# Reordering the layer-norm statistics tail across TensorE, ScalarE and VectorE: mean broadcast, its copy, first centering and the last square sums

A Trainium2 kernel in raw Bass, reviewed for correctness before it was run.

## The reference

~~~python
import jax, jax.numpy as jnp
from jax import lax
import numpy as np
D_MODEL = 1024
BATCH = 1
SEQ = 512
DEPTH = 2
N_META = 16
MIX_WIDTH = D_MODEL
POOL_WIDTH = MIX_WIDTH // 2
POOL_GROUPS = 4
POOL_GROUP_DIM = POOL_WIDTH // POOL_GROUPS
POOL_WINDOWS = (2, 4, 8, 16)
GLA_WIDTH = MIX_WIDTH - POOL_WIDTH
GLA_HEADS = 4
GLA_KEY_WIDTH = GLA_WIDTH // 2
GLA_DK = GLA_KEY_WIDTH // GLA_HEADS
GLA_DV = GLA_WIDTH // GLA_HEADS
GLA_GATE_RANK = 16
GLA_GATE_TEMP = 16.0
GLA_CHUNK = 64
GLA_PAD = GLA_CHUNK - N_META
D_FF = 2816
IN_PROJ_COLS = POOL_WIDTH + 2 * GLA_KEY_WIDTH + 2 * GLA_WIDTH + GLA_GATE_RANK
DEEPNORM_ALPHA = (2.0 * DEPTH) ** 0.25
DEEPNORM_BETA = (8.0 * DEPTH) ** -0.25
LN_EPS = 1e-5
RMS_EPS = 1e-6
kernel_name = "hymba_pool_gla_macaron_deepnorm"
def layer_norm(x, g, b):
    xf = x.astype(jnp.float32)
    mu = jnp.mean(xf, axis=-1, keepdims=True)
    var = jnp.mean(jnp.square(xf - mu), axis=-1, keepdims=True)
    y = (xf - mu) * lax.rsqrt(var + LN_EPS)
    return (y * g.astype(jnp.float32) + b.astype(jnp.float32)).astype(x.dtype)
def swiglu(x, w_gate, w_up, w_down):
    return (jax.nn.silu(x @ w_gate) * (x @ w_up)) @ w_down
def pool_mixer(u, w_pool, pool_scale):
    B_, T, _ = u.shape
    uf = u.astype(jnp.float32)
    cs = jnp.cumsum(uf, axis=1)
    t = jnp.arange(T)
    outs = []
    for gi, w in enumerate(POOL_WINDOWS):
        sl = slice(gi * POOL_GROUP_DIM, (gi + 1) * POOL_GROUP_DIM)
        c = cs[..., sl]
        shifted = jnp.pad(c, ((0, 0), (w, 0), (0, 0)))[:, :T]
        cnt = jnp.minimum(t + 1, w).astype(jnp.float32)
        mean = (c - shifted) / cnt[None, :, None]
        outs.append(mean - uf[..., sl])
    p = jnp.stack(outs, axis=2).astype(u.dtype)
    p = jnp.einsum('btgc,gcd->btgd', p, w_pool).reshape(B_, T, POOL_WIDTH)
    return p * pool_scale
def gla_chunked(q, k, v, log_a):
    B_, H, Tp, dk = q.shape
    dv = v.shape[-1]
    n = Tp // GLA_CHUNK
    def chunks(z):
        return jnp.moveaxis(z.reshape(B_, H, n, GLA_CHUNK, z.shape[-1]), 2, 0)
    mask = jnp.tril(jnp.ones((GLA_CHUNK, GLA_CHUNK), dtype=bool))[:, :, None]
    def step(S, xs):
        qc, kc, vc, gc = xs
        b = jnp.cumsum(gc, axis=2)
        o_inter = jnp.einsum('bhid,bhde->bhie', qc * jnp.exp(b), S)
        diff = b[:, :, :, None, :] - b[:, :, None, :, :]
        decay = jnp.where(mask, jnp.exp(jnp.where(mask, diff, 0.0)), 0.0)
        A = jnp.einsum('bhid,bhjd,bhijd->bhij', qc, kc, decay)
        o_intra = jnp.einsum('bhij,bhje->bhie', A, vc)
        b_last = b[:, :, -1:, :]
        S_new = S * jnp.exp(b_last[:, :, 0, :])[..., None] + jnp.einsum(
            'bhjd,bhje->bhde', kc * jnp.exp(b_last - b), vc)
        return S_new, o_inter + o_intra
    S0 = jnp.zeros((B_, H, dk, dv), jnp.float32)
    _, o = lax.scan(step, S0, (chunks(q), chunks(k), chunks(v), chunks(log_a)))
    return jnp.moveaxis(o, 0, 2).reshape(B_, H, Tp, dv)
def gla_mixer(q, k, v, r, g_lr, w_gate_up, b_gate, gla_norm_g):
    B_, T, _ = q.shape
    log_a = jax.nn.log_sigmoid((g_lr @ w_gate_up + b_gate).astype(jnp.float32)) / GLA_GATE_TEMP
    def heads(z, d):
        z = z.astype(jnp.float32).reshape(B_, T, GLA_HEADS, d).transpose(0, 2, 1, 3)
        return jnp.pad(z, ((0, 0), (0, 0), (GLA_PAD, 0), (0, 0)))
    qh = heads(q, GLA_DK) * (GLA_DK ** -0.5)
    kh = heads(k, GLA_DK)
    vh = heads(v, GLA_DV)
    gh = heads(log_a, GLA_DK)
    o = gla_chunked(qh, kh, vh, gh)[:, :, GLA_PAD:]
    o = o.transpose(0, 2, 1, 3)
    o = o * lax.rsqrt(jnp.mean(jnp.square(o), axis=-1, keepdims=True) + RMS_EPS)
    o = o.reshape(B_, T, GLA_WIDTH) * gla_norm_g.astype(jnp.float32)
    return (o * jax.nn.silu(r.astype(jnp.float32))).astype(q.dtype)
def setup_inputs(seed: int = 0) -> dict:
    key = jax.random.key(seed)
    ks = jax.random.split(key, 24)
    f32 = jnp.float32
    def nrm(k, shape, scale):
        return jax.random.normal(k, shape, f32) * scale
    L = DEPTH
    return {
        "x": nrm(ks[0], (BATCH, SEQ, D_MODEL), 1.0),
        "meta_tokens": nrm(ks[1], (N_META, D_MODEL), 1.0),
        "ffn1_w_gate": nrm(ks[2], (L, D_MODEL, D_FF), D_MODEL ** -0.5),
        "ffn1_w_up": nrm(ks[3], (L, D_MODEL, D_FF), D_MODEL ** -0.5),
        "ffn1_w_down": nrm(ks[4], (L, D_FF, D_MODEL), DEEPNORM_BETA * D_FF ** -0.5),
        "ln1_g": 1.0 + nrm(ks[5], (L, D_MODEL), 0.02),
        "ln1_b": nrm(ks[6], (L, D_MODEL), 0.02),
        "w_in": nrm(ks[7], (L, D_MODEL, IN_PROJ_COLS), D_MODEL ** -0.5),
        "w_gate_up": nrm(ks[8], (L, GLA_GATE_RANK, GLA_KEY_WIDTH), GLA_GATE_RANK ** -0.5),
        "b_gate": nrm(ks[9], (L, GLA_KEY_WIDTH), 0.1),
        "w_pool": nrm(ks[10], (L, POOL_GROUPS, POOL_GROUP_DIM, POOL_GROUP_DIM), POOL_GROUP_DIM ** -0.5),
        "pool_scale": 1.0 + nrm(ks[11], (L, POOL_WIDTH), 0.1),
        "gla_norm_g": 1.0 + nrm(ks[12], (L, GLA_WIDTH), 0.02),
        "w_out": nrm(ks[13], (L, MIX_WIDTH, D_MODEL), DEEPNORM_BETA * MIX_WIDTH ** -0.5),
        "ln2_g": 1.0 + nrm(ks[14], (L, D_MODEL), 0.02),
        "ln2_b": nrm(ks[15], (L, D_MODEL), 0.02),
        "ffn2_w_gate": nrm(ks[16], (L, D_MODEL, D_FF), D_MODEL ** -0.5),
        "ffn2_w_up": nrm(ks[17], (L, D_MODEL, D_FF), D_MODEL ** -0.5),
        "ffn2_w_down": nrm(ks[18], (L, D_FF, D_MODEL), DEEPNORM_BETA * D_FF ** -0.5),
        "ln3_g": 1.0 + nrm(ks[19], (L, D_MODEL), 0.02),
        "ln3_b": nrm(ks[20], (L, D_MODEL), 0.02),
    }
def reference(x, meta_tokens, ffn1_w_gate, ffn1_w_up, ffn1_w_down, ln1_g, ln1_b,
              w_in, w_gate_up, b_gate, w_pool, pool_scale, gla_norm_g, w_out,
              ln2_g, ln2_b, ffn2_w_gate, ffn2_w_up, ffn2_w_down, ln3_g, ln3_b):
    B_ = x.shape[0]
    meta = jnp.broadcast_to(meta_tokens[None].astype(x.dtype), (B_, N_META, D_MODEL))
    h = jnp.concatenate([meta, x], axis=1)
    a = DEEPNORM_ALPHA
    s0 = POOL_WIDTH
    s1 = s0 + GLA_KEY_WIDTH
    s2 = s1 + GLA_KEY_WIDTH
    s3 = s2 + GLA_WIDTH
    s4 = s3 + GLA_WIDTH
    for l in range(DEPTH):
        h = layer_norm(a * h + 0.5 * swiglu(h, ffn1_w_gate[l], ffn1_w_up[l], ffn1_w_down[l]),
                       ln1_g[l], ln1_b[l])
        z = h @ w_in[l]
        u_pool = z[..., :s0]
        q, k, v, r, g_lr = z[..., s0:s1], z[..., s1:s2], z[..., s2:s3], z[..., s3:s4], z[..., s4:]
        y_pool = pool_mixer(u_pool, w_pool[l], pool_scale[l])
        y_gla = gla_mixer(q, k, v, r, g_lr, w_gate_up[l], b_gate[l], gla_norm_g[l])
        y = jnp.concatenate([y_pool, y_gla], axis=-1) @ w_out[l]
        h = layer_norm(a * h + y, ln2_g[l], ln2_b[l])
        h = layer_norm(a * h + 0.5 * swiglu(h, ffn2_w_gate[l], ffn2_w_up[l], ffn2_w_down[l]),
                       ln3_g[l], ln3_b[l])
    return h[:, N_META:]
_drawn_inputs = setup_inputs
def setup_inputs(seed=0):
    import zlib
    import numpy as np
    out = dict(_drawn_inputs(seed))
    spreads = {}
    factors = {'b_gate': 6.077, 'gla_norm_g': 8.0}
    for name, (base, spread) in spreads.items():
        noise = np.random.default_rng([zlib.crc32(name.encode()), seed]).standard_normal(out[name].shape)
        drawn = base * np.exp(spread * noise) if base else spread * noise
        out[name] = __import__('jax').numpy.asarray(drawn.astype(out[name].dtype))
    for name, factor in factors.items():
        out[name] = (out[name] * factor).astype(out[name].dtype)
    return out
~~~

## The kernel before

This version passed the check below.

Parts that the change does not touch are left out, as marked.

~~~python
import itertools
from contextlib import ExitStack
import concourse.bass as bass
from concourse import mybir
F32 = mybir.dt.float32
F32R = mybir.dt.float32r
I32 = mybir.dt.int32
ALU = mybir.AluOpType
ACT = mybir.ActivationFunctionType
P = 128
D = 1024
SEQ = 512
DEPTH = 2
META = 16
T = SEQ + META
HALF = T // 2
KC = D // P
FF = 2816
MT = FF // P
PHASES = ((0, 6), (6, 6), (12, 6), (18, 4))
POOL_W = 512
GROUPS = 4
KEY_W = 256
HEADS = 4
DK = 64
DV = 128
RANK = 16
GATE_TEMP = 16.0
WINDOWS = (2, 4, 8, 16)
ALPHA = (2.0 * DEPTH) ** 0.25
DVE_CENTERS = 4
QUARTERS = 4
RMS_ROWS = HEADS * QUARTERS
LN_EPS = 1e-5
RMS_EPS = 1e-6
SLOTS = 4
RAWS = 2
TILES = 8
PIECE = TILES * P
CH = 128
NCH = SEQ // CH
TAIL = NCH * CH
LEVELS = (64, 32, 16, 8, 4, 2, 1)
CLASSIC = 3
BAND = 4
THIRDS = 3
BLOCK = BAND * P
FAST_DOWNS = len(PHASES) - 1
PAIRS = KC // 2
# ... lines 50 to 57 left out
FAST_ORDER = fast_order()
FAST = len(FAST_ORDER)
LAST_DOWN = 2 * CLASSIC + 2 * FAST
FFN_PIECES = LAST_DOWN + PAIRS
MIX_IN = 16
MIX_OUT = 8
LAYER_PIECES = 2 * FFN_PIECES + MIX_IN + MIX_OUT
IN_TILES = (4, 5, 6, 7, 8, 9, 10, 11, 0, 1, 2, 3, 12, 13, 14, 15)
C_LN = 0
C_BG = 48
C_PS = 50
C_GN = 54
C_WP = 64
C_GU = C_WP + GROUPS * P
C_GL = C_GU + KEY_W
C_ALL = C_GL + KC * RANK
S_ORDER = (1, 3, 2, 4)
V_ORDER = (3, 1, 2, 4)
GROUPS_ORDER = ([("q", 0), ("q", 1), ("k", 0), ("k", 1)] + [("v", h) for h in range(4)]
# ... lines 77 to 134 left out
NEGATED = list(itertools.accumulate(dma_adds(i) for i in range(DEPTH * LAYER_PIECES)))
LOADED = {}
USED_LAST = {}
# ... lines 138 to 156 left out
FIRST_TILES = ((0, 1), (1, 2), (2, 4), (4, 6), (6, 8))
START_ORDER = (("w", 0), ("x", 0), ("w", 1), ("x", 1), ("w", 2), ("x", 2), ("x", 3), ("w", 3), ("x", 4), ("x", 5),
# ... lines 159 to 163 left out
ALL = (0, HALF, 2)
OWN = (META, SEQ, 1)
# ... lines 166 to 169 left out
def build(nc, x_t, stream, params, out_t):
    ctx = ExitStack()
    with ctx:
        def sb(name, shape, dt=F32, where=ctx):
            return where.enter_context(nc.sbuf_tensor(name, shape, dt))
        def sem(name):
            return ctx.enter_context(nc.semaphore(name))
# ... lines 177 to 181 left out
        X = sb("X", [P, KC, T])
# ... lines 183 to 207 left out
        with ExitStack() as s1:
# ... lines 209 to 211 left out
            mean = sb("mean", [P, T], F32, s1)
            xhat = sb("xhat", [P, 2, T], F32, s1)
        with ExitStack() as s0:
            raw_first = sb("raw_first", [P, SLOTS, PIECE], F32, s0)
# ... lines 216 to 254 left out
        PS = [ctx.enter_context(nc.psum_tensor(f"PS{i}", [P, 2, 512], F32)) for i in range(4)]
# ... lines 256 to 259 left out
        def halves(ap, span=ALL):
            return ap[:, span[0]:T].rearrange("p (a b) -> p a b", a=span[2])
        def part(i, span, p):
            return PS[i][:, p, 0:halved(span)[1]]
        def tokens(span, p):
# ... lines 265 to 271 left out
        names = """par_loaded consts consts_dve masks raw_hi raw_neg piece_done out_stored setup row_sync
            silu_done prod_done h_hi_done h_lo_done down_evac
            resid_done sq_done s1_done s2_done mean_acc msq_acc mean_sq_done var_done std_done rstd_done mean_done
            mean_copied mean_spread rstd_spread pool_centered
            rank_hi_done rank_lo_done acc_first resid_first s1_first sq_first s2_first mean_first mean_first_copied centered_first
            rstd_first xhat_first x_hi_first
            centered xhat_done x_hi_done x_full_done x_lo_done warm_done
# ... lines 279 to 286 left out
        S = {n: sem(n) for n in names}
# ... lines 288 to 293 left out
        LN_PER = 3
# ... lines 295 to 311 left out
        def _(sp):
# ... lines 313 to 319 left out
            for n in range(SLOTS, DEPTH * LAYER_PIECES):
# ... lines 321 to 328 left out
                if buffer_of(n) < RAWS:
                    part = slice(0, width(n))
                    sp.dma_start(raw[:, buffer_of(n), part], stream[n // RAWS, n % RAWS, :, part])\
                        .then_inc(raw_full[buffer_of(n)], 16)
                else:
# ... lines 334 to 345 left out
        def _(pool):
            def add_raw(n):
                slot = n % SLOTS
                part = slice(0, PIECE) if kind_of(n) == "added" else high_half(n)
                to = slice(0, PIECE) if kind_of(n) == "added" else high_place(n)
                pool.wait_ge(S["raw_neg"], negated(n))
                pool.dma_start(w_lo[:, slot, to], stream[n // RAWS, n % RAWS, :, part],
                               accum_op=ALU.add).then_inc(lo_added[slot], 16)
            def split(n):
# ... lines 355 to 385 left out
            for n in range(SLOTS, DEPTH * LAYER_PIECES):
# ... lines 387 to 390 left out
                else:
                    split(n)
            pool.wait_ge(S["mean_first_copied"], DEPTH * LN_PER)
            pool.wait_ge(S["mean_copied"], DEPTH * LN_PER)
            for k in range(DVE_CENTERS, KC):
                nc.gpsimd.tensor_tensor(X[:, k, META:T], X[:, k, META:T], mean[:, META:T],
                                        ALU.subtract).then_inc(S["pool_centered"], 1)
        @block.tensor
        def _(pe):
# ... lines 400 to 516 left out
            def ffn(l, f, span):
                F22, FP = l * 44 + 22 * f, first_piece(l, f)
                LN = l * LN_PER + 2 * f
# ... lines 520 to 541 left out
                def last_down(mo, ks):
                    for k in ks:
                        pe.wait_ge(S["h_lo_done"], F22 + m0 + k + 1)
                        for o, tok in matmul_parts(mo % 4, span):
                            x = tile_products(o, tok, (LAST_DOWN + mo // 2) % SLOTS, nm * (mo % 2) + k, k, h_hi, h_lo,
                                              k == 0, k == nm - 1)
                    return x
                wait_piece(pe, FP + LAST_DOWN)
                pe.wait_ge(S["silu_done"], F22 + MT - 1)
                last_down(0, range(nm - 1))
                pe.wait_ge(S["prod_done"], F22 + MT - 1)
                last_down(1, range(nm - 1))
                last_down(0, [nm - 1]).then_inc(S["last_acc"], 1)
                last_down(1, [nm - 1]).then_inc(S["piece_done"], 1)
                for mo in range(2, KC):
                    wait_piece(pe, FP + LAST_DOWN + mo // 2)
                    if mo < 4:
                        pe.wait_ge(S["silu_done" if mo % 2 == 0 else "prod_done"], F22 + MT)
                    else:
                        pe.wait_ge(S["resid_done"], LN * KC + (mo - 3))
                    if mo == KC - 1:
                        last_product(mo % 4, (LAST_DOWN + mo // 2) % SLOTS, h_hi, h_lo, nm, nm, span)
                        break
                    last_down(mo, range(nm)).then_inc(S["last_acc" if mo % 2 == 0 else "piece_done"], 1)
            def ln_stats(LN, span):
                n_tok, blocks = stat_blocks(span)
                def columns(bank, sums, p):
                    for c in range(p * blocks // 2, (p + 1) * blocks // 2):
                        tok = slice(span[0] + c * n_tok, span[0] + (c + 1) * n_tok)
                        m = nc.tensor.matmul(PS[0][0:n_tok, bank, c:c + 1], sums[:, tok], ones_mean[:, 0:1],
                                             start=True, stop=True)
                    return m
                def spread_mean(p):
                    return nc.tensor.matmul(part(1, span, p), ones_mean[:, :], sum_x[:, tokens(span, p)],
                                            start=True, stop=True)
                def spread_rstd(p):
                    for i in range(blocks // 2):
                        c = p * blocks // 2 + i
                        m = nc.tensor.matmul(PS[3][:, p, i * n_tok:(i + 1) * n_tok],
                                             col_rstd[0:n_tok, c:c + 1].to_broadcast([n_tok, P]), ident[0:n_tok, 0:n_tok],
                                             start=True, stop=True)
                    return m
                pe.wait_ge(S["masks"], 1)
                pe.wait_ge(S["consts_dve"], 1)
                pe.wait_ge(S["resid_first"], LN + 1)
                pe.wait_ge(S["s1_first"], LN + 1)
                columns(0, sum_x, 0)
                pe.wait_ge(S["s2_first"], LN + 1)
                columns(1, sum_sq, 0)
                spread_mean(0).then_inc(S["mean_first"], 1)
                pe.wait_ge(S["s1_done"], LN * 7 + 7)
                columns(0, sum_x, 1).then_inc(S["mean_acc"], 1)
                pe.wait_ge(S["s2_done"], LN * 7 + 7)
                columns(1, sum_sq, 1).then_inc(S["msq_acc"], 1)
                pe.wait_ge(S["resid_done"], LN * KC + KC)
                spread_mean(1).then_inc(S["mean_spread"], 1)
                pe.wait_ge(S["rstd_done"], LN + 1)
                spread_rstd(0).then_inc(S["rstd_first"], 1)
                spread_rstd(1).then_inc(S["rstd_spread"], 1)
            def group_free(l, idx):
                kind, n = GROUPS_ORDER[idx]
                at = {"q": ("qkv_evac", 8, n), "k": ("qkv_evac", 8, 2 + n), "v": ("qkv_evac", 8, 4 + n),
                      "u": ("u_evac", 4, n), "w": ("w_evac", 4, n), "r": ("sr_evac", 4, n),
                      "p": ("wop_evac", 8, n)}.get(kind)
                if kind == "g":
                    pe.wait_ge(S["resid_done"], l * 24 + (8 + n + 1))
                else:
                    pe.wait_ge(S[at[0]], l * at[1] + (at[2] + 1))
            def mixer(l, span):
                FP = l * LAYER_PIECES + FFN_PIECES
                LN = l * LN_PER + 1
                pe.wait_ge(S["par_loaded"], l * 16 + 16)
                pe.wait_ge(S["rank_lo_done"], l + 1)
                for k in range(KC):
                    chunk_products(LN, k, 2, FP)
                    for half in range(2):
                        for x in (x_hi, x_lo):
                            m = nc.tensor.matmul(PS[2][0:2 * RANK, half, 0:HALF], w_rank[:, k, :],
                                                 x[:, k, half * HALF:(half + 1) * HALF],
                                                 start=k == 0 and x is x_hi, stop=k == KC - 1 and x is x_lo)
                m.then_inc(S["glr_acc"], 1)
                pieces = [2]
                def project(idx, span=ALL, small=()):
                    wait_piece(pe, FP + pieces[0])
                    group_free(l, idx - 2)
                    parts = product_parts(idx % 2, pieces[0] % 4, x_hi, x_lo, KC, span=span)
                    beside(iter(small), parts, 2 * span[2]).then_inc(S["piece_done"], 1)
                    pieces[0] += 1
                def beside(small, parts, every):
                    for i, m in enumerate(parts):
                        if i % every == every - 1:
                            next(small, None)
                    for _ in small:
                        pass
                    return m
                def pool_product(idx, g):
                    pe.wait_ge(S["pool_done"], l * 4 + (g + 1))
                    group_free(l, idx - 2)
                    for half in range(2):
                        m = nc.tensor.matmul(PS[idx % 2][:, half, 0:HALF], par[:, C_WP + g * P:C_WP + (g + 1) * P],
                                             ft[:, g % 2, half * HALF:(half + 1) * HALF], start=True, stop=True)
                    m.then_inc(S["pw_acc"], 1)
                def gate_logits():
                    pe.wait_ge(S["glr_done"], l + 1)
# ... lines 646 to 757 left out
                def spread_rms(h):
# ... lines 759 to 768 left out
                    m.then_inc(S["rms_spread"], 1)
                def out_free(idx, mo, part):
                    if mo % 2 == 0:
                        wait_piece(pe, FP + MIX_IN + part * 4 + mo // 2)
                    group_free(l, idx - 2)
                def pool_part(mo, small=()):
# ... lines 775 to 856 left out
        def _(act):
# ... lines 858 to 902 left out
            def ffn(l, f, span):
                FP = first_piece(l, f)
# ... lines 905 to 970 left out
                        hidden_high(l, f, was_a, span)
                    elif was == "down" and kind == "up":
                        act.wait_ge(S["piece_done"], fast_piece(l, f, i))
                        hidden_high(l, f, sum(PHASES[was_a]), span)
                    if follows:
                        sum_high(l, f, i + 1, 3)
                        sum_high(l, f, i + 1, 4)
                act.wait_ge(S["c12_done"], fast_index(l, f, FAST))
                silu_of(bank_set(FAST - 1), layout)
                whole_high(last + 2)
                hidden_high(l, f, MT - 1, span)
                whole_high(last + 3)
                if f == 0:
                    act.wait_ge(S["par_loaded"], l * 16 + 16)
                    nc.scalar.activation(w_rank[:, :, 0:RANK], rank_weights(), ACT.Copy).then_inc(S["rank_hi_done"], 1)
                squares(l, 2 * f, last + PAIRS - SLOTS - l * LAYER_PIECES, 2, span)
            def high(l, n):
                if n >= LAYER_PIECES and type(l) is int and l == DEPTH - 1:
                    return
                act.wait_ge(S["piece_done"], l * LAYER_PIECES + (n - SLOTS + 1))
                wait_raw(act, l * LAYER_PIECES + n)
                nc.scalar.activation(w_hi[:, n % SLOTS, :], raw[:, n % RAWS, :], ACT.Copy).then_inc(S["raw_hi"], 1)
                if dma_adds(l * LAYER_PIECES + n):
                    negative(l * LAYER_PIECES + n, slice(0, PIECE), raw[:, n % RAWS, :])
            def squares(l, r, n, per_piece, span):
                LN = l * LN_PER + r
                act.wait_ge(S["consts_dve"], 1)
                nc.scalar.activation(warm[:, 1:2], warm[:, 0:1], ACT.Sqrt).then_inc(S["warm_done"], 1)
                for k in range(KC):
                    if k == KC - 1:
                        act.wait_ge(S["resid_first"], LN + 1)
                        act.wait_ge(S["s2_done"], LN * 7 + (k - 2))
                        tok = tokens(span, 0)
                        nc.scalar.activation(sq[:, k % 2, tok], X[:, k, tok], ACT.Square).then_inc(S["sq_first"], 1)
                        tok = tokens(span, 1)
                    else:
                        tok = slice(span[0], T)
                    act.wait_ge(S["resid_done"], LN * KC + (k + 1))
                    if 2 <= k < KC - 1:
                        act.wait_ge(S["s2_done"], LN * 7 + max(k - 2, 1))
                    nc.scalar.activation(sq[:, k % 2, tok], X[:, k, tok], ACT.Square).then_inc(S["sq_done"], 1)
                    if (k + 1) % per_piece == 0 and k < KC - 1:
                        high(l, n + SLOTS)
                        n += 1
            def norm(l, r, n, span, final=False):
                LN = l * LN_PER + r
                act.wait_ge(S["par_loaded"], l * 16 + 16)
                def copy_mean(p):
                    return nc.scalar.activation(mean[:, tokens(span, p)], part(1, span, p), ACT.Copy)
                act.wait_ge(S["mean_first"], LN + 1)
                copy_mean(0).then_inc(S["mean_first_copied"], 1)
                act.wait_ge(S["var_done"], LN + 1)
                n_tok, blocks = stat_blocks(span)
                nc.scalar.activation(col_std[0:n_tok, 0:blocks], col_var[0:n_tok, 0:blocks], ACT.Sqrt)\
                    .then_inc(S["std_done"], 1)
                act.wait_ge(S["mean_spread"], LN + 1)
                copy_mean(1).then_inc(S["mean_copied"], 1)
                g = C_LN + 16 * r
                def affine(out, k, tok):
                    normed = X[:, k, tok] if final else xhat[:, k % 2, tok]
                    return nc.scalar.activation(out[:, k, tok], normed, ACT.Identity, bias=par[:, g + 8 + k:g + 9 + k],
                                                scale=par[:, g + k:g + k + 1])
                for k in range(KC):
                    tok = slice(span[0], T)
                    if k == 0:
                        act.wait_ge(S["xhat_first"], LN + 1)
                        if not final:
                            affine(x_hi, 0, tokens(span, 0)).then_inc(S["x_hi_first"], 1)
                            tok = tokens(span, 1)
                    act.wait_ge(S["xhat_done"], LN * KC + (k + 1))
                    if not final:
                        affine(x_hi, k, tok).then_inc(S["x_hi_done"], 1)
                    affine(X, k, slice(span[0], T)).then_inc(S["x_full_done"], 1)
                    if k == 0:
                        high(l, n + SLOTS)
            def mixer(l, span):
                def evac(idx, out, scale=1.0):
                    wait_stream(act, l, idx)
                    nc.scalar.activation(halves(out), pair(idx % 2), ACT.Copy, scale=scale).then_inc(S["qkv_evac"], 1)
                def exp_of(i):
                    act.wait_ge(S["arg_done"], l * 8 + (i + 2))
                    e = ex[:, 2 * (i % 2):2 * (i % 2) + 2, :] if LEVELS[i] <= META // 2 else \
                        ex[:, 2 * (i % 2):2 * (i % 2) + 2, 0:SEQ]
                    nc.scalar.activation(e, e, ACT.Exp, scale=1.0 / GATE_TEMP).then_inc(S["exp_done"], 1)
                def v_to_tokens(h):
                    act.wait_ge(S["vtr_acc"], l * 4 + (h + 1))
                    nc.scalar.activation(v_tok[:, h, :, :].rearrange("p c d -> p (c d)"), PS[3][:, 1, :],
                                         ACT.Copy).then_inc(S["v_tok_done"], 1)
                def k_to_tokens(t):
                    act.wait_ge(S["ktr_acc"], l * 2 + (t + 1))
                    nc.scalar.activation(kd_tok[:, t, :, :].rearrange("p c d -> p (c d)"), PS[3][:, 1, :],
                                         ACT.Copy).then_inc(S["kd_tok_done"], 1)
                n0 = FFN_PIECES + SLOTS
                evac(0, qk[:, 0, :], DK ** -0.5)
                evac(1, qk[:, 1, :], DK ** -0.5)
                high(l, n0)
                high(l, n0 + 1)
                evac(2, qk[:, 2, :])
                high(l, n0 + 2)
                nc.scalar.preload_act_table(ACT.Exp)
                for t in range(2):
                    act.wait_ge(S["z_acc"], l * 2 + (t + 1))
                    nc.scalar.activation(halves(bcum[:, t, :]), pair(2 + t), ACT.Identity,
                                         bias=par[:, C_BG + t:C_BG + t + 1]).then_inc(S["zb_done"], 1)
                act.wait_ge(S["abs_done"], l + 1)
# ... lines 1076 to 1148 left out
            def layer(l, span):
# ... lines 1150 to 1153 left out
                ffn(l, 1, span)
                norm(l, 2, LAYER_PIECES - 1, span, final=span == OWN)
            for l in range(DEPTH - 1):
                layer(l, ALL)
# ... lines 1158 to 1161 left out
        def _(dve):
            V = nc.vector
# ... lines 1164 to 1276 left out
            def gate_low(n):
                part = low_half(n)
                dve.wait_ge(S["raw_hi"], n - SLOTS + 1)
                V.tensor_tensor(w_lo[:, n % SLOTS, part], raw_halves(n)[0], w_hi[:, n % SLOTS, part].bitcast(F32),
                                ALU.subtract).then_inc(lo_done[n % SLOTS], 1)
            def sum_low(l, f, i, j):
# ... lines 1283 to 1335 left out
                        h_low(l, f, 1, span)
                        h_low(l, f, 2, span)
                    elif was == "up" and kind == "up":
                        h_low(l, f, was_a, span)
                    elif was == "down" and kind == "up":
                        h_low(l, f, sum(PHASES[was_a]), span)
                    dve.wait_ge(S["p3_acc"], i_all + 1)
                    dve.wait_ge(S["u2_copied"], i_all + 1)
                    V.tensor_tensor(PS[ps][:, 1, 0:n], PS[ps][:, 1, 0:n], u2_copy[:, 0:n],
                                    ALU.add).then_inc(S["c12_done"], 1)
                    if i == 0:
                        t_low(l, f, 1, span)
                    elif was == "up" and kind == "up":
                        t_low(l, f, was_a, span)
                    if follows:
                        sum_low(l, f, i + 1, 3)
                        sum_low(l, f, i + 1, 4)
                fast_prod(l, f, MT - 1, bank_set(FAST - 1), span)
                hidden_low(l, f, MT - 1, span)
                if f == 0:
                    dve.wait_ge(S["par_loaded"], l * 16 + 16)
                    dve.wait_ge(S["rank_hi_done"], l + 1)
                    V.tensor_tensor(w_rank[:, :, RANK:2 * RANK], rank_weights(),
                                    w_rank[:, :, 0:RANK].bitcast(F32), ALU.subtract).then_inc(S["rank_lo_done"], 1)
                def ready(mo):
                    if mo % 2 == 0:
                        return "last_acc", (2 * l + f) * PAIRS + mo // 2 + 1
                    return "piece_done", FP + LAST_DOWN + mo // 2 + 1
                resid(l * LN_PER + 2 * f, ready, 4, span)
            def resid(LN, ready, pairs, span):
                tok = slice(span[0], T)
                def add_square(k):
                    dve.wait_ge(S["sq_done"], LN * KC + (k + 1))
                    if k == 1:
                        V.tensor_tensor(sum_sq[:, tok], sq[:, 0, tok], sq[:, 1, tok], ALU.add).then_inc(S["s2_done"], 1)
                    elif k > 1:
                        dve.wait_ge(S["s2_done"], LN * 7 + (k - 1))
                        V.tensor_tensor(sum_sq[:, tok], sum_sq[:, tok], sq[:, k % 2, tok], ALU.add).then_inc(S["s2_done"], 1)
                for mo in range(KC - 1):
                    name, value = ready(mo)
                    dve.wait_ge(S[name], value)
                    V.tensor_tensor(halves(X[:, mo, :], span), halves(X[:, mo, :], span), pair(mo % pairs, span),
                                    ALU.add).then_inc(S["resid_done"], 1)
                    if mo >= 1:
                        dve.wait_ge(S["resid_done"], LN * KC + (mo + 1))
                        if mo > 1:
                            dve.wait_ge(S["s1_done"], LN * 7 + (mo - 1))
                        V.tensor_tensor(sum_x[:, tok], X[:, 0, tok] if mo == 1 else sum_x[:, tok], X[:, mo, tok],
                                        ALU.add).then_inc(S["s1_done"], 1)
                        add_square(mo)
                k = KC - 1
                dve.wait_ge(S["s1_done"], LN * 7 + 6)
                def add_last(p):
                    h = tokens(span, p)
                    if p == 0:
                        dve.wait_ge(S["acc_first"], LN + 1)
                    else:
                        name, value = ready(k)
                        dve.wait_ge(S[name], value)
                    V.tensor_tensor(X[:, k, h], X[:, k, h], part(k % pairs, span, p), ALU.add)\
                        .then_inc(S["resid_done" if p else "resid_first"], 1)
                def last_sum(p):
                    h = tokens(span, p)
                    dve.wait_ge(S["resid_done" if p else "resid_first"], LN * KC + KC if p else LN + 1)
                    V.tensor_tensor(sum_x[:, h], sum_x[:, h], X[:, k, h], ALU.add).then_inc(S["s1_done" if p else "s1_first"], 1)
                def last_square(p):
                    h = tokens(span, p)
                    dve.wait_ge(S["s2_done"], LN * 7 + 6)
                    dve.wait_ge(S["sq_done" if p else "sq_first"], LN * KC + KC if p else LN + 1)
                    V.tensor_tensor(sum_sq[:, h], sum_sq[:, h], sq[:, k % 2, h], ALU.add)\
                        .then_inc(S["s2_done" if p else "s2_first"], 1)
                add_last(0)
                last_sum(0)
                add_last(1)
                last_square(0)
                last_sum(1)
                last_square(1)
            def norm(LN, span, final=False):
                n_tok, blocks = stat_blocks(span)
                tok = slice(span[0], T)
                def center(k, h=tok):
                    out = X[:, k, h] if final else xhat[:, k % 2, h]
                    return V.tensor_tensor(out, X[:, k, h], mean[:, h], ALU.subtract)
                def center_first(p):
                    h = tokens(span, p)
                    if final:
                        return V.tensor_tensor(X[:, 0, h], X[:, 0, h], part(1, span, p), ALU.subtract)
                    return center(0, h)
                def center_spread(k):
                    x = halves(X[:, k, :], halved(span))
                    return V.tensor_tensor(x, x, pair(1, halved(span)), ALU.subtract)
                def scale_first(p):
                    h = tokens(span, p)
                    x = X[:, 0, h] if final else xhat[:, 0, h]
                    return V.tensor_tensor(x, x, part(3, span, p), ALU.mult)
                def scale(k):
                    x = halves(X[:, k, :] if final else xhat[:, k % 2, :], halved(span))
                    V.tensor_tensor(x, x, pair(3, halved(span)), ALU.mult).then_inc(S["xhat_done"], 1)
                dve.wait_ge(S["mean_acc"], LN + 1)
                V.tensor_copy(col_mean[0:n_tok, 0:blocks], PS[0][0:n_tok, 0, 0:blocks]).then_inc(S["mean_done"], 1)
                dve.wait_ge(S["mean_done"], LN + 1)
                V.tensor_tensor(col_mean_sq[0:n_tok, 0:blocks], col_mean[0:n_tok, 0:blocks], col_mean[0:n_tok, 0:blocks],
                                ALU.mult).then_inc(S["mean_sq_done"], 1)
                dve.wait_ge(S["mean_sq_done"], LN + 1)
                dve.wait_ge(S["msq_acc"], LN + 1)
                V.scalar_tensor_tensor(out=col_var[0:n_tok, 0:blocks], in0=PS[0][0:n_tok, 1, 0:blocks], scalar=LN_EPS,
                                       in1=col_mean_sq[0:n_tok, 0:blocks], op0=ALU.add, op1=ALU.subtract)\
                    .then_inc(S["var_done"], 1)
                dve.wait_ge(S["mean_first_copied"], LN + 1)
                center_first(0).then_inc(S["centered_first"], 1)
                dve.wait_ge(S["std_done"], LN + 1)
                V.reciprocal(col_rstd[0:n_tok, 0:blocks], col_std[0:n_tok, 0:blocks]).then_inc(S["rstd_done"], 1)
                dve.wait_ge(S["mean_copied"], LN + 1)
                center_first(1).then_inc(S["centered"], 1)
                if final:
                    for k in range(1, DVE_CENTERS):
                        center_spread(k).then_inc(S["centered"], 1)
                dve.wait_ge(S["rstd_first"], LN + 1)
                dve.wait_ge(S["centered_first"], LN + 1)
                scale_first(0).then_inc(S["xhat_first"], 1)
                dve.wait_ge(S["rstd_spread"], LN + 1)
                dve.wait_ge(S["centered"], LN * KC + 1)
                scale_first(1).then_inc(S["xhat_done"], 1)
                if final:
                    for k in range(1, KC):
                        if k < DVE_CENTERS:
                            dve.wait_ge(S["centered"], LN * KC + (k + 1))
                        else:
                            dve.wait_ge(S["pool_centered"], k - DVE_CENTERS + 1)
                        scale(k)
                    return
                def lo(k):
                    dve.wait_ge(S["x_full_done"], LN * KC + (k + 1))
                    V.tensor_tensor(x_lo[:, k, tok], X[:, k, tok], x_hi[:, k, tok].bitcast(F32),
                                    ALU.subtract).then_inc(S["x_lo_done"], 1)
                center(1).then_inc(S["centered"], 1)
                for k in range(1, KC):
                    dve.wait_ge(S["centered"], LN * KC + (k + 1))
                    scale(k)
                    lo(k - 1)
                    if k < KC - 1:
                        center(k + 1).then_inc(S["centered"], 1)
                lo(KC - 1)
            def mixer(l, span):
                tok = slice(span[0], T)
                pair_exp = [ex[:, 0:2, :], ex[:, 2:4, :]]
                steps = {"pool": 0, "kq": 0, "arg": 0}
                def step(name, total, ins):
                    steps[name] = steps.get(name, 0) + 1
                    ins.then_inc(S[name], 1)
                    dve.wait_ge(S[name], l * total + steps[name])
                dve.wait_ge(S["glr_acc"], l + 1)
                V.tensor_copy(halves(glr[:, :]), PS[2][0:2 * RANK, :, 0:HALF]).then_inc(S["glr_done"], 1)
                V.memset(acc_a[:, :, :, :], 0.0).then_inc(S["acc_zero"], 1)
                dve.wait_ge(S["zb_done"], l * 2 + 2)
                V.scalar_tensor_tensor(out=ex[:, 0:2, :], in0=bcum[:, :, :], scalar=-1.0, in1=bcum[:, :, :],
                                       op0=ALU.mult, op1=ALU.max).then_inc(S["abs_done"], 1)
                dve.wait_ge(S["ln_done"], l + 1)
                step("b_step", 2, V.scalar_tensor_tensor(out=bcum[:, :, :], in0=bcum[:, :, :], scalar=0.0,
                                                         in1=ex[:, 0:2, :], op0=ALU.min, op1=ALU.subtract))
                step("b_step", 2, V.tensor_tensor_scan(bcum[:, 0, :], chunk_mask[:, :], bcum[:, 0, :], 0.0,
                                                       ALU.mult, ALU.add))
                V.tensor_tensor_scan(bcum[:, 1, :], chunk_mask[:, :], bcum[:, 1, :], 0.0,
                                     ALU.mult, ALU.add).then_inc(S["b_done"], 1)
                dve.wait_ge(S["b_done"], l + 1)
                def chunks(ap, n=CH, upto=SEQ):
                    return ap[:, :, 0:upto].rearrange("p t (c i) -> p t c i", i=n)
                b4 = chunks(bcum)
                for t in range(2):
                    i = V.tensor_tensor(chunks(pair_exp[1])[:, t], b4[:, t, :, CH - 1:CH].to_broadcast([P, NCH, CH]),
                                        b4[:, t], ALU.subtract)
                    i.then_inc(S["arg_done"] if t == 1 else S["arg_step"], 1)
                dve.wait_ge(S["exp_done"], l * 9 + 1)
                V.tensor_copy(elast[:, :, :], chunks(pair_exp[0])[:, :, :, CH - 1])
                V.tensor_tensor(qe[0:DK, 0, :, :], qk[0:DK, 0:2, :], ex[0:DK, 0:2, :], ALU.mult).then_inc(S["qe_done"], 1)
                V.tensor_tensor(qe[DK:P, 1, :, :], qk[DK:P, 0:2, :], ex[DK:P, 0:2, :], ALU.mult).then_inc(S["qe_done"], 1)
                dve.wait_ge(S["qe_done"], l * 2 + 2)
                def arguments(i):
                    s = LEVELS[i]
                    upto = T if s <= META // 2 else SEQ
                    e = chunks(pair_exp[i % 2], 2 * s, upto)
                    b = chunks(bcum, 2 * s, upto)
                    nb = upto // (2 * s)
                    for t in range(2):
                        ref = b[:, t, :, s - 1:s].to_broadcast([P, nb, s])
# ... lines 1521 to 1722 left out
            def layer(l, span):
# ... lines 1724 to 1727 left out
                ffn(l, 1, span)
                norm(l * LN_PER + 2, span, final=span == OWN)
            for l in range(DEPTH - 1):
                layer(l, ALL)
# ... lines 1732 to 1737 left out
def kernel(x, meta_tokens, ffn1_w_gate, ffn1_w_up, ffn1_w_down, ln1_g, ln1_b, w_in, w_gate_up, b_gate, w_pool,
# ... lines 1739 to 1742 left out
    A = np.asarray
# ... lines 1744 to 1747 left out
    for l in range(DEPTH):
        for f, (wg, wu, wd) in enumerate(((ffn1_w_gate, ffn1_w_up, ffn1_w_down), (ffn2_w_gate, ffn2_w_up, ffn2_w_down))):
# ... lines 1750 to 1764 left out
            if f == 0:
                stream[n:n + MIX_IN] = tiles(A(w_in)[l][:, :16 * P])[list(IN_TILES)]
                n += MIX_IN
                wo = tiles(A(w_out)[l])
                for part in range(2):
                    for mo in range(0, KC, 2):
                        stream[n, :, 0:4] = wo[mo, :, 4 * part:4 * part + 4]
                        stream[n, :, 4:8] = wo[mo + 1, :, 4 * part:4 * part + 4]
                        n += 1
        for r, (g, b) in enumerate(((ln1_g, ln1_b), (ln2_g, ln2_b), (ln3_g, ln3_b))):
# ... lines 1775 to 1785 left out
    aps = [nc.dram_tensor(name, a.shape, F32, kind="ExternalInput").ap() for name, a in arrays.items()]
    out = nc.dram_tensor("out_t", (D, SEQ), F32, kind="ExternalOutput").ap()
# ... lines 1788 to 1791 left out
~~~

## The change

The change shortens the serial path from the last residual add to the reciprocal standard deviation. TensorE issues the remaining statistics columns before it broadcasts the mean. ScalarE takes the square root before it copies the mean to SBUF, and VectorE computes the reciprocal before it centers. VectorE centers chunk 0 straight from the broadcast mean in PSUM, so it no longer waits for the copy. The square sum of chunk 6 moves behind the first half of the last residual add, so ScalarE can start the last square earlier.

~~~diff
--- before.py
+++ after.py
@@ -587,13 +587,13 @@
                 pe.wait_ge(S["s1_first"], LN + 1)
                 columns(0, sum_x, 0)
                 pe.wait_ge(S["s2_first"], LN + 1)
                 columns(1, sum_sq, 0)
-                spread_mean(0).then_inc(S["mean_first"], 1)
                 pe.wait_ge(S["s1_done"], LN * 7 + 7)
                 columns(0, sum_x, 1).then_inc(S["mean_acc"], 1)
                 pe.wait_ge(S["s2_done"], LN * 7 + 7)
                 columns(1, sum_sq, 1).then_inc(S["msq_acc"], 1)
+                spread_mean(0).then_inc(S["mean_first"], 1)
                 pe.wait_ge(S["resid_done"], LN * KC + KC)
                 spread_mean(1).then_inc(S["mean_spread"], 1)
                 pe.wait_ge(S["rstd_done"], LN + 1)
                 spread_rstd(0).then_inc(S["rstd_first"], 1)
@@ -1016,14 +1016,14 @@
                 LN = l * LN_PER + r
                 act.wait_ge(S["par_loaded"], l * 16 + 16)
                 def copy_mean(p):
                     return nc.scalar.activation(mean[:, tokens(span, p)], part(1, span, p), ACT.Copy)
-                act.wait_ge(S["mean_first"], LN + 1)
-                copy_mean(0).then_inc(S["mean_first_copied"], 1)
                 act.wait_ge(S["var_done"], LN + 1)
                 n_tok, blocks = stat_blocks(span)
                 nc.scalar.activation(col_std[0:n_tok, 0:blocks], col_var[0:n_tok, 0:blocks], ACT.Sqrt)\
                     .then_inc(S["std_done"], 1)
+                act.wait_ge(S["mean_first"], LN + 1)
+                copy_mean(0).then_inc(S["mean_first_copied"], 1)
                 act.wait_ge(S["mean_spread"], LN + 1)
                 copy_mean(1).then_inc(S["mean_copied"], 1)
                 g = C_LN + 16 * r
                 def affine(out, k, tok):
@@ -1381,9 +1381,10 @@
                         if mo > 1:
                             dve.wait_ge(S["s1_done"], LN * 7 + (mo - 1))
                         V.tensor_tensor(sum_x[:, tok], X[:, 0, tok] if mo == 1 else sum_x[:, tok], X[:, mo, tok],
                                         ALU.add).then_inc(S["s1_done"], 1)
-                        add_square(mo)
+                        if mo < KC - 2:
+                            add_square(mo)
                 k = KC - 1
                 dve.wait_ge(S["s1_done"], LN * 7 + 6)
                 def add_last(p):
                     h = tokens(span, p)
@@ -1404,10 +1405,11 @@
                     dve.wait_ge(S["sq_done" if p else "sq_first"], LN * KC + KC if p else LN + 1)
                     V.tensor_tensor(sum_sq[:, h], sum_sq[:, h], sq[:, k % 2, h], ALU.add)\
                         .then_inc(S["s2_done" if p else "s2_first"], 1)
                 add_last(0)
+                add_square(KC - 2)
+                add_last(1)
                 last_sum(0)
-                add_last(1)
                 last_square(0)
                 last_sum(1)
                 last_square(1)
             def norm(LN, span, final=False):
@@ -1417,11 +1419,10 @@
                     out = X[:, k, h] if final else xhat[:, k % 2, h]
                     return V.tensor_tensor(out, X[:, k, h], mean[:, h], ALU.subtract)
                 def center_first(p):
                     h = tokens(span, p)
-                    if final:
-                        return V.tensor_tensor(X[:, 0, h], X[:, 0, h], part(1, span, p), ALU.subtract)
-                    return center(0, h)
+                    out = X[:, 0, h] if final else xhat[:, 0, h]
+                    return V.tensor_tensor(out, X[:, 0, h], part(1, span, p), ALU.subtract)
                 def center_spread(k):
                     x = halves(X[:, k, :], halved(span))
                     return V.tensor_tensor(x, x, pair(1, halved(span)), ALU.subtract)
                 def scale_first(p):
@@ -1440,13 +1441,13 @@
                 dve.wait_ge(S["msq_acc"], LN + 1)
                 V.scalar_tensor_tensor(out=col_var[0:n_tok, 0:blocks], in0=PS[0][0:n_tok, 1, 0:blocks], scalar=LN_EPS,
                                        in1=col_mean_sq[0:n_tok, 0:blocks], op0=ALU.add, op1=ALU.subtract)\
                     .then_inc(S["var_done"], 1)
-                dve.wait_ge(S["mean_first_copied"], LN + 1)
-                center_first(0).then_inc(S["centered_first"], 1)
                 dve.wait_ge(S["std_done"], LN + 1)
                 V.reciprocal(col_rstd[0:n_tok, 0:blocks], col_std[0:n_tok, 0:blocks]).then_inc(S["rstd_done"], 1)
-                dve.wait_ge(S["mean_copied"], LN + 1)
+                dve.wait_ge(S["mean_first"], LN + 1)
+                center_first(0).then_inc(S["centered_first"], 1)
+                dve.wait_ge(S["mean_spread"], LN + 1)
                 center_first(1).then_inc(S["centered"], 1)
                 if final:
                     for k in range(1, DVE_CENTERS):
                         center_spread(k).then_inc(S["centered"], 1)
@@ -1467,8 +1468,9 @@
                 def lo(k):
                     dve.wait_ge(S["x_full_done"], LN * KC + (k + 1))
                     V.tensor_tensor(x_lo[:, k, tok], X[:, k, tok], x_hi[:, k, tok].bitcast(F32),
                                     ALU.subtract).then_inc(S["x_lo_done"], 1)
+                dve.wait_ge(S["mean_copied"], LN + 1)
                 center(1).then_inc(S["centered"], 1)
                 for k in range(1, KC):
                     dve.wait_ge(S["centered"], LN * KC + (k + 1))
                     scale(k)
~~~

## The check

The check is the build for the chip, then a run in the instruction-level simulator with its race detector on. The run must end, and the outputs must be finite and agree with the reference within bounds. The ways it can end:

A. it passes
B. a data race: two accesses to the same memory (SBUF, PSUM or DRAM) that nothing orders, a PSUM bank conflict among them
C. a semaphore race: a wait that different increments can meet, or an increment or clear that is not ordered with a wait and can change what the wait sees
D. deadlock or hang: instructions wait on each other for ever, whether the build finds the cycle, the simulator stops, or the run times out
E. NaN or inf turns up in an output or on the way
F. wrong values: finite, but they differ from the reference by more than the check allows
G. a read of memory that was never written or still holds another tile's data, or an access out of bounds
H. the build refuses the kernel: no space, an operand or instruction that the hardware rules do not allow, or a check of the builder such as low-precision accumulation
I. the chip stops the program with an error

## The review, before the run

**Residual and square sums (VectorE with ScalarE).** Per LN, `s2_done` still receives seven increments: k=1..5 in the loop, `add_square(KC - 2)` as the sixth, `last_square(1)` as the seventh.
- `add_square(6)` waits for `sq_done` LN*8+7 and `s2_done` LN*7+5. Both come from work that does not depend on it.
- ScalarE's k=7 square overwrites `sq[:, 1]` after `s2_done` LN*7+5, so `add_square(5)` has read it. The k=6 square overwrites `sq[:, 0]` after count 4.
- `last_square(0)` waits for LN*7+6, which the moved call now supplies.
- `add_last(0)` now runs ahead of `add_square(6)`. It needs only `acc_first`, and the FFN's TensorE path to it needs `resid_done` LN*8+4. No cycle.
- `last_sum(0)` still waits for `resid_first`. Moving `add_last(1)` ahead of it touches the other token half.

**TensorE order.** `spread_mean(0)` reads the first half of `sum_x`, complete since `s1_first`. It writes PS[1] bank 0 after `resid_first`, so an earlier residual read of that bank has ended. `spread_mean(1)` still waits for all of `resid_done`. `mean_first` and `mean_spread` keep one increment per LN, six in all.

**Deadlock.** ScalarE now waits for `var_done` before `mean_first`. VectorE reaches `var_done` with only `mean_acc` and `msq_acc`, both incremented without `mean_first`. VectorE issues the reciprocal before waiting for `mean_spread`, and TensorE increments `mean_spread` before waiting for `rstd_done`. The chain closes.

**SBUF `mean` and `xhat`.** `center(1)` still reads `mean`, behind the new `dve.wait_ge(S["mean_copied"], LN + 1)`. GpSimd waits for both copy counts at 6. `xhat[:, 0]` is reused only after the previous LN's `lo(KC - 1)` waited for `x_full_done`.

**Next writer of PS[1].** `x_hi_first` follows both copies in ScalarE program order. `xhat_first` follows both `center_first` calls in VectorE order. Later products gated by these are covered.

**Operands and numerics.** `part(1, span, p)` matches `tokens(span, p)`, as `scale_first` already assumes for PS[3]. One operand is PSUM and one SBUF. The mean is the same fp32 value, so no numerical change.

**Least trusted place: two readers of PS[1].** ScalarE runs `act.wait_ge(S["mean_first"], LN + 1)` and `copy_mean(0)`, reading `part(1, span, 0)`. VectorE runs `dve.wait_ge(S["mean_first"], LN + 1)` and `center_first(0)`, reading the same `part(1, span, 0)`. Both waits are met by the same TensorE increment, and no semaphore orders the two reads. The same holds for half 1, where both wait only for `mean_spread`. In the final LN, `center_spread(1..3)` also reads both banks without `mean_copied`.

Each half has its own bank, and each read covers all 128 partitions, so all four quadrants coincide. The old code ordered every such pair through `mean_first_copied` and `mean_copied`, including the final PSUM path.

The overlap is likely in time too. `std_done` releases a tiny reciprocal followed by `center_first(0)`, while ScalarE goes from Sqrt directly to `copy_mean(0)`. With 264 columns, the copy takes about (172+264)/1.2 ≈ 360 ns, longer than the reciprocal.

The Trainium skill's PSUM page says a ScalarE read and a VectorE read of one bank and quadrant at once raise a collision and can return wrong data. It asks for a semaphore guard per bank. No bytes are written by either side, so a detector that looks only for write conflicts would let this through. A detector with a bank rule would report it at the first LN. That is the main uncertainty.

A 0.41, B 0.52, C 0.02, D 0.02, E 0.005, F 0.01, G 0.005, H 0.005, I 0.005

Forecast: B

## The result

The version failed with a data race.

~~~text
PsumBankConflict: PSUM bank conflict (core 0): Activation READ(PS1) and the earlier DVE READ(PS1) both use PSUM bank 2, partitions 0-31, and nothing orders them: the earlier instruction is DVE instruction #536 and engine Activation is only synchronized with DVE instructions through #534. Two engines may not access one 2048-byte PSUM bank within the same 32-partition quadrant at the same time, reads included and whether or not their bytes overlap (here partitions 0-127 on DVE and 0-127 on Activation): the bank is one single-ported RAM per partition and the hardware does not arbitrate. On trn2 the NEFF runs to completion and NRT reports TRAINIUM_NC_ERROR_TYPE_PSUM_COLLISION (NRT_EXEC_COMPLETED_WITH_ERR, code 1004), a colliding read can return corrupted data and a colliding Activation or DVE write is mostly dropped; measured for every pairing of a PE write, an Activation read or write and a DVE read or write in one block, clean across quadrants and across banks. Order the two with a semaphore wait, or put them on different banks. (neuron-cc's scheduler fences such pairs, in a pass concourse does not run; Tile serializes the accesses to each PSUM bank.)
Prior Instruction I-24248 : DVE TensorTensor wait:S[mean_first]>=1 out=[dt.float32@xhat_set:[[1056, 128], [1, 264]]] in=[dt.float32@X_set:[[4224, 128], [1, 264]], dt.float32@PS1_set:[[1024, 128], [1, 264]]] op=AluOpType.subtract  update:S[centered_first]++1
Current Instruction I-19327 : ACT Activation wait:S[mean_first]>=1 out=[dt.float32@mean_set:[[528, 128], [1, 264]]] in=[dt.float32@PS1_set:[[1024, 128], [1, 264]], 0, 1, 0] func=ActivationFunctionType.Copy  update:S[mean_first_copied]++1
~~~

## The repair

A later version passed the same check. Against the failing version:

~~~diff
--- before.py
+++ after.py
@@ -1016,20 +1016,24 @@
                 LN = l * LN_PER + r
                 act.wait_ge(S["par_loaded"], l * 16 + 16)
                 def copy_mean(p):
                     return nc.scalar.activation(mean[:, tokens(span, p)], part(1, span, p), ACT.Copy)
                 act.wait_ge(S["var_done"], LN + 1)
                 n_tok, blocks = stat_blocks(span)
                 nc.scalar.activation(col_std[0:n_tok, 0:blocks], col_var[0:n_tok, 0:blocks], ACT.Sqrt)\
                     .then_inc(S["std_done"], 1)
                 act.wait_ge(S["mean_first"], LN + 1)
+                if not final:
+                    act.wait_ge(S["centered_first"], LN + 1)
                 copy_mean(0).then_inc(S["mean_first_copied"], 1)
                 act.wait_ge(S["mean_spread"], LN + 1)
+                if not final:
+                    act.wait_ge(S["centered"], LN * KC + 1)
                 copy_mean(1).then_inc(S["mean_copied"], 1)
                 g = C_LN + 16 * r
                 def affine(out, k, tok):
                     normed = X[:, k, tok] if final else xhat[:, k % 2, tok]
                     return nc.scalar.activation(out[:, k, tok], normed, ACT.Identity, bias=par[:, g + 8 + k:g + 9 + k],
                                                 scale=par[:, g + k:g + k + 1])
                 for k in range(KC):
                     tok = slice(span[0], T)
                     if k == 0:
@@ -1438,21 +1442,21 @@
                 V.tensor_tensor(col_mean_sq[0:n_tok, 0:blocks], col_mean[0:n_tok, 0:blocks], col_mean[0:n_tok, 0:blocks],
                                 ALU.mult).then_inc(S["mean_sq_done"], 1)
                 dve.wait_ge(S["mean_sq_done"], LN + 1)
                 dve.wait_ge(S["msq_acc"], LN + 1)
                 V.scalar_tensor_tensor(out=col_var[0:n_tok, 0:blocks], in0=PS[0][0:n_tok, 1, 0:blocks], scalar=LN_EPS,
                                        in1=col_mean_sq[0:n_tok, 0:blocks], op0=ALU.add, op1=ALU.subtract)\
                     .then_inc(S["var_done"], 1)
                 dve.wait_ge(S["std_done"], LN + 1)
                 V.reciprocal(col_rstd[0:n_tok, 0:blocks], col_std[0:n_tok, 0:blocks]).then_inc(S["rstd_done"], 1)
-                dve.wait_ge(S["mean_first"], LN + 1)
+                dve.wait_ge(S["mean_first_copied" if final else "mean_first"], LN + 1)
                 center_first(0).then_inc(S["centered_first"], 1)
-                dve.wait_ge(S["mean_spread"], LN + 1)
+                dve.wait_ge(S["mean_copied" if final else "mean_spread"], LN + 1)
                 center_first(1).then_inc(S["centered"], 1)
                 if final:
                     for k in range(1, DVE_CENTERS):
                         center_spread(k).then_inc(S["centered"], 1)
                 dve.wait_ge(S["rstd_first"], LN + 1)
                 dve.wait_ge(S["centered_first"], LN + 1)
                 scale_first(0).then_inc(S["xhat_first"], 1)
                 dve.wait_ge(S["rstd_spread"], LN + 1)
                 dve.wait_ge(S["centered"], LN * KC + 1)
~~~

## Which parts matter

Each of these was run through the same check:

- only the part of the repair at lines 1025 to 1027 (from `copy_mean(0).then_inc(S["mean_first_copied"], 1)`) of the failing version: failed with a data race, as before
- only the part of the repair at lines 1447 to 1449 (from `dve.wait_ge(S["mean_first"], LN + 1)`) of the failing version: failed with a data race, as before

## Why

**The fault.** The failing version lets VectorE and ScalarE read the same PSUM bank with nothing ordering the two reads.

- On VectorE, `center_first(p)` now subtracts `part(1, span, p)` in every LN. Before the change, only the final LN read PSUM there.
- Its two waits became `dve.wait_ge(S["mean_first"], LN + 1)` and `dve.wait_ge(S["mean_spread"], LN + 1)`. They had been on `mean_first_copied` and `mean_copied`.
- On ScalarE, `copy_mean(p)` reads the same `part(1, span, p)` behind the same two semaphores.

Both engines are released by one TensorE increment. That orders each read after the matmul and says nothing about one read against the other.

**How the message comes about.** Each `PS` tensor is `[P, 2, 512]` in F32, which is two banks, so half 0 of PS1 is bank 2. Both printed instructions wait for `S[mean_first]>=1`. `LN + 1` is 1, so this is LN 0, half 0. The VectorE output is `xhat_set`, which is the path that is not final.

ScalarE's last wait on VectorE before the copy is `var_done`. In VectorE code order the variance, the reciprocal and `center_first(0)` follow each other. If #536 is the centering, #534 is the variance, which fits "only synchronized with DVE instructions through #534". In the other direction, `std_done` orders only the Sqrt, which now stands before `copy_mean(0)`.

Half 1 has the same hole. `copy_mean(1)` and `center_first(1)` both wait only for `mean_spread`. In the final LN the reads of `center_spread` are unordered as well. The message shows only the first pair.

**The repair.** It picks an order for each path.

- When the LN is not final, ScalarE waits for `centered_first` LN + 1 and `centered` LN*KC + 1, so VectorE reads each bank first. `centered` gets eight increments in such an LN: `center_first(1)`, `center(1)` and `center(2)` to `center(7)`. So LN*KC + 1 is exactly `center_first(1)`.
- In the final LN, VectorE again waits for `mean_first_copied` and `mean_copied`, so ScalarE reads first. The second wait also covers `center_spread(1..3)`, which follows it.

No cycle arises. `std_done` precedes ScalarE's new waits, and VectorE's waits in `norm` before the two `center_first` calls in those LNs are on ScalarE only through `std_done` and otherwise on TensorE or on VectorE's own earlier instructions; its `mean_copied` wait comes after both calls. In the final LN, ScalarE does not wait for the centering before its copies.

These waits cure the fault. The increments sit on the reading instructions themselves, so one read has finished before the other starts.

The part runs agree that both halves are needed. The ScalarE guards alone leave the final LN open, and the VectorE waits alone leave the other LNs open. Each part failed with a data race. Their full messages are not printed, so which pair each one reported is inferred from the code.

**Not the fault.** The later `spread_mean(0)`, the moved `add_square(KC - 2)`, the earlier `add_last(1)`, the Sqrt before the copy and the reciprocal before the centering all stay in the version that passed. The `mean_copied` wait before `center(1)` also stays.

**Not settled.** The runs do not show whether the reads would overlap in time on hardware, nor what the repair costs in time.

## On a chip

It could do harm on a chip if the two reads overlap. The Trainium skill's page "PSUM — Partial Sum Buffer" reports that a ScalarE read together with a VectorE read of one bank and quadrant raises `PSUM_COLLISION` (status 1004) and mostly returns wrong data, and the tool message says that a colliding read can return corrupted data. Whether these two reads overlap in practice is not run.

## The review in hindsight

The review was right in both cause and letter. The deciding step was to list the readers of PS[1] and compare their waits: "Both waits are met by the same TensorE increment, and no semaphore orders the two reads." It then checked that the bank and all four quadrants coincide, and that the old code had ordered the pair through the copy semaphores. It also said that a detector with a bank rule would report at the first LN, which the printed `>=1` confirms.

It named half 1 and the final LN's `center_spread` reads as further unordered pairs. The two part runs fit the reading that the final and the other LNs each needed their own guard.

The 0.41 left on a pass rested mainly on the chance of a detector that sees only write conflicts. The list of outcomes already counted a PSUM bank conflict under data races, so that doubt could have been smaller. The estimate of overlap in time was not needed, since the detector objects to missing order. The message names the VectorE read as the earlier one, while the estimate had ScalarE going straight to its copy.

## What to carry to other kernels

When a change makes an engine read PSUM directly instead of an SBUF copy, list every other engine that touches that bank and 32-partition quadrant, readers included. Two consumers released by one producer's semaphore are ordered after the producer but not, by that alone, against each other. Check every variant of the code path: here the final and the other LNs each needed their own wait, and repairing one alone still failed.
